# A change to a kernel

A Trainium2 kernel in raw Bass. Each change is traced through the code before it is run; then its result is given, and at the end why.

## The inputs

From the reference program:

~~~python
D_MODEL = 1024
BATCH = 1
SEQ = 256
DEPTH = 2
DEC_BATCH = 1
DEC_SEQ = 64
PAST_LEN = 512
CHUNK = 64
N_MLSTM_LAYERS = (DEPTH + 1) // 2
N_POOL_LAYERS = DEPTH // 2
MLSTM_HEADS = 4
MLSTM_HEAD_DIM = D_MODEL // MLSTM_HEADS
POOL_WINDOWS = (2, 4, 8, 16)
POOL_GROUP = D_MODEL // len(POOL_WINDOWS)
POOL_STATE = max(POOL_WINDOWS) - 1
N_MEM = 256
XATTN_HEADS = 4
XATTN_HEAD_DIM = D_MODEL // XATTN_HEADS
PEER_HEADS = 8
PEER_N_KEYS = 128
PEER_EXPERTS = PEER_N_KEYS * PEER_N_KEYS
PEER_QUERY_DIM = 256
PEER_HALF = PEER_QUERY_DIM // 2
PEER_TOPK = 16
PEER_BLOCK = 256
EPS = 1e-6
kernel_name = "streaming_mlstm_pool_peer_step"
F32 = jnp.float32
_drawn_inputs = setup_inputs
def setup_inputs(seed: int = 0) -> dict:
    key = jax.random.key(seed)
    ks = iter(jax.random.split(key, 40))
    D, H, dh = D_MODEL, MLSTM_HEADS, MLSTM_HEAD_DIM
    def nrm(shape, scale=1.0):
        return jax.random.normal(next(ks), shape, F32) * scale
    def gain(shape):
        return 1.0 + 0.02 * jax.random.normal(next(ks), shape, F32)
    return {
        "x_prompt": nrm((BATCH, SEQ, D)),
        "x_sample": nrm((DEC_BATCH, DEC_SEQ, D)),
        "state_mlstm_C": nrm((N_MLSTM_LAYERS, DEC_BATCH, H, dh, dh), 0.1),
        "state_mlstm_n": nrm((N_MLSTM_LAYERS, DEC_BATCH, H, dh), 0.1),
        "state_mlstm_m": nrm((N_MLSTM_LAYERS, DEC_BATCH, H)),
        "state_pool": nrm((N_POOL_LAYERS, DEC_BATCH, POOL_STATE, D)),
        "cache_mem_k": nrm((DEPTH, DEC_BATCH, N_MEM, XATTN_HEADS, XATTN_HEAD_DIM)),
        "cache_mem_v": nrm((DEPTH, DEC_BATCH, N_MEM, XATTN_HEADS, XATTN_HEAD_DIM)),
        "mem_prompt": nrm((BATCH, N_MEM, D)),
        "g_mix": gain((DEPTH, D)),
        "w_mlstm_in": nrm((N_MLSTM_LAYERS, D, 4 * D + 2 * H), D ** -0.5),
        "b_mlstm_i": nrm((N_MLSTM_LAYERS, H), 0.1),
        "b_mlstm_f": jnp.linspace(3.0, 6.0, H, dtype=F32)[None, :] + nrm((N_MLSTM_LAYERS, H), 0.1),
        "g_mlstm_head": gain((N_MLSTM_LAYERS, D)),
        "w_mlstm_out": nrm((N_MLSTM_LAYERS, D, D), D ** -0.5),
        "w_pool": nrm((N_POOL_LAYERS, len(POOL_WINDOWS), POOL_GROUP, POOL_GROUP), POOL_GROUP ** -0.5),
        "s_pool": gain((N_POOL_LAYERS, D)),
        "g_xattn": gain((DEPTH, D)),
        "g_mem": gain((DEPTH, D)),
        "w_xq": nrm((DEPTH, D, D), D ** -0.5),
        "w_xk": nrm((DEPTH, D, D), D ** -0.5),
        "w_xv": nrm((DEPTH, D, D), D ** -0.5),
        "w_xo": nrm((DEPTH, D, D), D ** -0.5),
        "g_ffn": gain((DEPTH, D)),
        "w_peer_q": nrm((DEPTH, D, PEER_HEADS * PEER_QUERY_DIM), D ** -0.5),
        "peer_keys": nrm((DEPTH, PEER_HEADS, 2, PEER_N_KEYS, PEER_HALF), PEER_HALF ** -0.5),
        "peer_u": nrm((DEPTH, PEER_EXPERTS, D), D ** -0.5),
        "peer_v": nrm((DEPTH, PEER_EXPERTS, D), PEER_HEADS ** -0.5),
        "g_final": gain((D,)),
    }
def setup_inputs(seed=0):
    import zlib
    import numpy as np
    out = dict(_drawn_inputs(seed))
    spreads = {}
    factors = {'s_pool': 2.821, 'g_xattn': 3.929, 'g_mem': 2.836, 'g_final': 2.733}
    for name, (base, spread) in spreads.items():
        noise = np.random.default_rng([zlib.crc32(name.encode()), seed]).standard_normal(out[name].shape)
        drawn = base * np.exp(spread * noise) if base else spread * noise
        out[name] = __import__('jax').numpy.asarray(drawn.astype(out[name].dtype))
    for name, factor in factors.items():
        out[name] = (out[name] * factor).astype(out[name].dtype)
    return out
~~~

## The kernel

This version passes the check below. Parts that the changes do not touch are left out, as marked.

~~~python
from contextlib import ExitStack
import numpy as np
import concourse.bass as bass
import concourse.mybir as mybir
F32, F32R, BF16, U32 = mybir.dt.float32, mybir.dt.float32r, mybir.dt.bfloat16, mybir.dt.uint32
ALU, ACT, AX = mybir.AluOpType, mybir.ActivationFunctionType, mybir.AxisListType
P = 128
D = 1024
KD = D // P
TOK = 320
TILES = ((0, 128), (128, 128), (256, 64))
NP_ = 256
NS = 64
H = 4
DH = D // H
VA = DH + 1
MEM = 256
PH = 8
HP = 2 * PH
NK = 128
TOPK = 16
SLOTS = PH * TOPK
NB = NK
LAG = 56
GB = 20
XU = 4
AHEAD = LAG - GB - XU
UV = (NB - LAG) // 8
GC = 16
NGC = TOK // GC
EPS = 1e-6
NEG = -1e30
POOLW = (2, 4, 8, 16)
POOLST = 15
STAGES = [
# ... lines 36 to 48 left out
DJ, AJ = {}, {}
# ... lines 50 to 54 left out
G_JOBS, U_JOB = (0, 1, 2, 4), 3
GB_UBANKS = (2, 3)
DBANKS = (2, 3, 4, 5)
ABANKS = (0, 1, 6, 7)
WEIGHTS = [("qk", 4), ("vo", 4), ("out", 2), ("memk0", 2), ("memv0", 2), ("xq0", 2), ("xo0", 2), ("pq0", 4),
           ("U0", 64), ("memk1", 2), ("memv1", 2), ("xq1", 2), ("xo1", 2), ("pq1", 4), ("U1", 64)]
WC = {}
# ... lines 62 to 65 left out
def job_after(name, local):
    if name == "qk" or name[:2] == "xq":
        return "d", DJ[name] + 4 * (local + 1)
    if name == "vo":
        return ("d", DJ["v"] + 3 * (local + 1)) if local < 2 else ("a", AJ["o"] + 3 * (local - 1))
    if name[:3] == "mem":
        return "d", DJ[name] + 2 * (local + 1)
    if name[:2] == "pq":
        return "a", AJ[name] + 4 * (local + 1)
    return "d", DJ[name] + 3 * (local + 1)
def by_feature(name):
    return name == "qk" or name[1] == "q"
SPLIT = {}
_lo = _used = 0
_prev = None
for _n, _k in WEIGHTS:
    if _n[0] == "U":
        SPLIT[_n, 0] = _lo, _used, _prev
        _lo, _used, _prev = _lo + 4 * NB, _used + 3 * NB, ("a", AJ["uv" + _n[1]] + NB - LAG)
        continue
    for _i in range(_k):
        SPLIT[_n, _i] = _lo, _used, _prev
        _lo, _used, _prev = _lo + 16, _used + (12 if by_feature(_n) else 15), job_after(_n, _i)
def split_base(l, block):
    return SPLIT[f"pq{l}", 0][0] + 4 * block
def used_base(l, block):
    return SPLIT[f"pq{l}", 0][1] + 3 * block
GAINS = ("mix0", "head", "mem0", "xn0", "fn0", "mix1", "spool", "mem1", "xn1", "fn1", "final")
NORMS = ("mix0", "xn0", "fn0", "mix1", "xn1", "fn1", "final")
def tri():
    return np.where(np.tril(np.ones((P, P), bool)), np.float32(0), np.float32(NEG)).astype(np.float32)
# ... lines 97 to 122 left out
    def __init__(self, eng, sem):
        self.eng, self.sem, self.n, self.i, self.per, self.base = eng, sem, 0, None, 0, 0
    def __call__(self, ins):
        self.n += 1
        ins.then_inc(self.sem, 1)
        self.eng.wait_ge(self.sem, self.n if self.i is None else self.i * self.per + self.n)
    def after(self, back):
        if self.n > back:
            self.eng.wait_ge(self.sem, self.n - back)
    def mark(self, ins):
        self.n += 1
        ins.then_inc(self.sem, 1)
    def restart(self):
        self.after(0)
        self.eng.sem_clear(self.sem)
        self.n = 0
    def loop(self, i, per):
        self.i, self.per, self.base = i, per, self.n
    def done(self, iterations):
        assert self.n - self.base == self.per, (self.n - self.base, self.per)
        self.n, self.i = self.base + iterations * self.per, None
def build(nc, t_in, t_out):
    with ExitStack() as ctx:
        def sb(name, cols, dt=F32):
            return ctx.enter_context(nc.sbuf_tensor(name, [P, cols], dt))
        def sem(name):
            return ctx.enter_context(nc.semaphore(name))
        g_dram = [nc.dram_tensor(f"gates_{l}", (NGC, P, NK // 8, 8 * GC), F32, kind="Internal").ap() for l in range(2)]
# ... lines 151 to 161 left out
        psum = ctx.enter_context(nc.psum_tensor("psum", [P, 8, 512], F32))
        def view(t, off, *dims):
            n = int(np.prod(dims))
            a = t[:, off:off + n]
            if len(dims) == 2:
                return a.rearrange("p (a b) -> p a b", b=dims[1])
            if len(dims) == 3:
                return a.rearrange("p (a b c) -> p a b c", b=dims[1], c=dims[2])
            if len(dims) == 4:
                return a.rearrange("p (a b c d) -> p a b c d", b=dims[1], c=dims[2], d=dims[3])
            return a
# ... lines 173 to 177 left out
        W = [view(w_ring, s * KD * 512, KD, 512) for s in range(2)]
# ... lines 179 to 266 left out
        top_ready, exp_ready, picked_ready, oh_ready = (
            sem(n) for n in ("top_ready", "exp_ready", "picked_ready", "oh_ready"))
        w_hi_ready, w_lo_ready, quarter_used = (sem(n) for n in ("w_hi_ready", "w_lo_ready", "quarter_used"))
        vhi_ready, v_split, p_split, v_summed, acc_emptied, acc_copied = (
            sem(n) for n in ("vhi_ready", "v_split", "p_split", "v_summed", "acc_emptied", "acc_copied"))
# ... lines 272 to 274 left out
        def at(i, per, n):
            return n if i is None else i * per + n
        filled_sem = {"d": d_filled, "a": a_filled}
        def chunk_quarter(name, local, i, q, part):
            raw = W[(WC[name] + local) % 2]
            if by_feature(name):
                return raw[:, 2 * q:2 * q + 2, bass.ds(i * P, P)], wq[:, q, part]
            return raw[:, i * 2 + q // 2, (q % 2) * 2 * P:(q % 2 + 1) * 2 * P], wq_row[:, q, part]
        def lower_group(eng, name, local, i):
            for q in range(4):
                raw, dst = chunk_quarter(name, local, i, q, 1)
                eng.wait_ge(w_hi_ready, i * 4 + (SPLIT[name, local][0] + q + 1))
                eng.tensor_tensor(dst, raw, chunk_quarter(name, local, i, q, 0)[1].bitcast(F32), ALU.subtract
                                  ).then_inc(w_lo_ready, 1)
        def quarter(block, m, q):
            return block[:, 2 * q:2 * q + 2, m * P:(m + 1) * P] if block.shape[-1] == 512 else block[:, m, 2 * q:2 * q + 2, :]
        def x_ready(norm, t):
            if norm == "mix0":
                return x_loaded[t], 16
            if norm in ("xn0", "xn1"):
                return (d_emptied, DJ["out"] + 4 + t) if norm == "xn0" else (pooled, 9 + t + 1)
            if norm in ("fn0", "fn1"):
                return d_emptied, DJ["xo" + norm[2]] + 4 + t
            l = 0 if norm == "mix1" else 1
            return (acc_emptied, 4 * l + 2 * t + 2) if t < 2 else (d_emptied, DJ[f"fold{l}"] + 2)
        @block.sync
        def _(sp):
            for k, (off, rows) in enumerate(TILES):
                src = t_in["x_prompt"][0, off:off + rows] if k < 2 else t_in["x_sample"][0]
                sp.dma_start(x[0:rows, k, :], src).then_inc(x_loaded[k], 16)
            flat = [(n, k) for n, cnt in WEIGHTS for k in range(cnt)]
            def chunk(stage, local, src):
                c = WC[stage] + local
                if c >= 2:
                    name, k = flat[c - 2]
                    sp.wait_ge(w_lo_ready, SPLIT[name, 0][0] + (16 * (k + 1) if name[0] != "U" else 8 * (k + 1)))
                    if name[0] == "U":
                        sp.wait_ge(v_split, NB * (int(name[1]) + 1))
                sp.dma_start(W[c % 2], src).then_inc(w_loaded[c % 2], 16)
            def stage(name, src):
                for k in range(src.shape[0]):
                    chunk(name, k, src[k])
            stage("qk", t_in["w_qk"])
            stage("vo", t_in["w_vo"])
            stage("out", t_in["w_out"])
            for l in range(2):
                if l == 0:
                    sp.wait_ge(state_stored, 64)
                else:
                    sp.wait_ge(p_split, NB)
                    sp.dma_start(wpool, t_in["w_pool"]).then_inc(pool_loaded, 16)
                    sp.dma_start(arena[:, 2048:4352], t_in["bands"]).then_inc(pool_loaded, 16)
                    sp.wait_ge(prefix_clear, 1)
                    sp.dma_start(u[NS:NS + POOLST, 2, :], t_in["state_pool"]).then_inc(prefix_loaded, 16)
                sp.dma_start(memx, t_in["mem_prompt"].rearrange("(b p) d -> p b d", p=P)).then_inc(mem_loaded, 16)
                chunk(f"memk{l}", 0, t_in["w_xk"][l][0])
                sp.dma_start(skT, t_in["cache_kT"][l].rearrange("(b p) m -> p b m", p=P)).then_inc(cache_loaded, 16)
                sp.dma_start(sv_, t_in["cache_v"][l].rearrange("(b p) d -> p b d", p=P)).then_inc(cache_loaded, 16)
                chunk(f"memk{l}", 1, t_in["w_xk"][l][1])
                stage(f"memv{l}", t_in["w_xv"][l])
                stage(f"xq{l}", t_in["w_xq"][l])
                stage(f"xo{l}", t_in["w_xo"][l])
                stage(f"pq{l}", t_in["w_pq"][l])
                U, V = t_in["peer_u"][l], t_in["peer_v"][l]
                for k in range(2):
                    sp.wait_ge(w_lo_ready, split_base(l, 4 * (3 + k)))
                    sp.dma_start(Ublk[k], U[k]).then_inc(w_loaded[k], 16)
                ubase = split_base(l, HP)
                with sp.Fori(0, (LAG - XU) // 4) as i:
                    for s in range(2):
                        sp.wait_ge(w_lo_ready, i * 16 + (ubase + 8 * (s + 1)))
                        sp.dma_start(Ublk[s], U[i * 2 + (2 + s)]).then_inc(w_loaded[s], 16)
                def u_load(i, q):
                    sp.wait_ge(w_lo_ready, i * 32 + (ubase + 4 * LAG + 8 * (q + 1)))
                    sp.dma_start(Ublk[q % 2], U[i * 4 + (LAG // 2 + 2 + q)]).then_inc(w_loaded[q % 2], 16)
                def v_load(i, q):
                    sp.wait_ge(v_split, i * 8 + (NB * l + 2 * q + 2))
                    sp.dma_start(v_raw[q % 2], V[i * 4 + (2 + q)]).then_inc(v_loaded[q % 2], 16)
                def g_load(i):
                    sp.wait_ge(p_split, i * 8 + NB * l)
                    sp.wait_ge(g_loaded, i * 16 + 16 * (16 * l + 1))
                    sp.dma_start(g_ring[:, (i + 1) % 2], g_dram[l][:, :, i + 1].rearrange("c j x -> j c x")
                                 ).then_inc(g_loaded, 16)
                def round_loads(i, u_chunks):
                    for q in range(4):
                        if q < u_chunks:
                            u_load(i, q)
                        v_load(i, q)
                sp.wait_ge(g_stored[0], 16 * (NGC // 2) * (l + 1))
                sp.dma_start(v_raw[0], V[0]).then_inc(v_loaded[0], 16)
                sp.wait_ge(g_stored[1], 16 * (NGC // 2) * (l + 1))
                sp.dma_start(g_ring[:, 0], g_dram[l][:, :, 0].rearrange("c j x -> j c x")).then_inc(g_loaded, 16)
                sp.dma_start(v_raw[1], V[1]).then_inc(v_loaded[1], 16)
                for s in range(2):
                    sp.wait_ge(w_lo_ready, ubase + 4 * (LAG - XU) + 8 * (s + 1))
                    sp.dma_start(Ublk[s], U[LAG // 2 + s]).then_inc(w_loaded[s], 16)
                sp.wait_ge(g_loaded, 16 * (16 * l + 1))
                sp.dma_start(g_ring[:, 1], g_dram[l][:, :, 1].rearrange("c j x -> j c x")).then_inc(g_loaded, 16)
                round_loads(0, 4)
                with sp.Fori(1, UV - 1) as i:
                    g_load(i)
                    round_loads(i, 4)
                g_load(UV - 1)
                round_loads(UV - 1, 2)
                with sp.Fori(UV, 15) as i:
                    g_load(i)
                    round_loads(i, 0)
                for q in range(2):
                    v_load(15, q)
        @block.gpsimd
        def _(pool):
            pool.dma_start(ident, t_in["constants"][:, 0:P]).then_inc(ident_loaded, 16)
            def gain_load(k):
                if k >= 2:
                    sm, v = {"mix0": (u_ready, 3), "head": (y_ready, 12), "mem0": (mu_ready, 2), "xn0": (u_ready, 6),
                             "fn0": (u_ready, 9), "mix1": (u_ready, 12), "spool": (pooled, 12),
                             "mem1": (mu_ready, 4), "xn1": (u_ready, 15)}[GAINS[k - 2]]
                    pool.wait_ge(sm, v)
                pool.dma_start(gain[:, k % 2], t_in["gains"][k].partition_broadcast(P)).then_inc(gain_loaded[k % 2], 16)
            gain_load(0)
            pool.dma_start(wg, t_in["w_gates"]).then_inc(mix_loaded, 16)
            pool.dma_start(b4[0:4, :], t_in["b_gates"]).then_inc(mix_loaded, 16)
            pool.wait_ge(init_done, 1)
            pool.dma_start(cst[:, P:], t_in["constants"][:, P:]).then_inc(tables_loaded, 16)
            pool.dma_start(m0c[:, 2, :], t_in["state_m"].partition_broadcast(P)).then_inc(mix_loaded, 16)
            pool.dma_start(C_aug, t_in["state_Cn"].rearrange("(b p) e -> p b e", p=P)).then_inc(mix_loaded, 16)
            gain_load(1)
            def lower_chunk(name, local, first=0):
                with pool.Fori(first, 4) as i:
                    lower_group(pool, name, local, i)
            for name in ("qk", "vo"):
                for c in range(4):
                    lower_chunk(name, c)
            gain_load(2)
            lower_group(pool, "out", 0, 0)
            pool.wait_ge(d_emptied, DJ["state"] + 16)
            for buf, out in ((C_new, "Cn_p"), (C_aug, "Cn_s")):
                pool.dma_start(t_out[out].rearrange("(b p) e -> p b e", p=P), buf).then_inc(state_stored, 16)
            pool.dma_start(t_out["m_p"], selev[0:1, H:2 * H]).then_inc(state_stored, 16)
            pool.dma_start(t_out["m_s"], selev[0:1, 3 * H:4 * H]).then_inc(state_stored, 16)
            lower_chunk("out", 0, 1)
            gain_load(3)
            lower_chunk("out", 1)
            for l in range(2):
                if l == 0:
                    gain_load(4)
                else:
                    pool.wait_ge(u_ready, 12)
                    pool.dma_start(t_out["pool_p"], u[P - POOLST:P, 1, :]).then_inc(pool_stored, 16)
                    pool.dma_start(t_out["pool_s"], u[NS - POOLST:NS, 2, :]).then_inc(pool_stored, 16)
                    gain_load(7)
                    gain_load(8)
                    gain_load(9)
                pool.wait_ge(d_emptied, DJ[f"memk{l}"] + 4)
                pool.dma_start(t_out["mem_k"][l].rearrange("(b p) d -> p b d", p=P), mk).then_inc(mem_stored, 16)
                pool.wait_ge(d_emptied, DJ[f"memv{l}"] + 4)
                pool.dma_start(t_out["mem_v"][l].rearrange("(b p) d -> p b d", p=P), mv_).then_inc(mem_stored, 16)
                for c in range(2):
                    lower_chunk(f"xq{l}", c)
                pool.wait_ge(d_filled, DJ[f"sc{l}"] + 12)
                pool.dma_start(keysT, t_in["peer_keys"][l]).then_inc(keys_loaded, 16)
                for c in range(2):
                    lower_chunk(f"xo{l}", c)
                if l == 0:
                    gain_load(5)
                    gain_load(6)
                else:
                    gain_load(10)
                def lower_parts(i, per, block, raw, m):
                    for q in range(4):
                        pool.wait_ge(w_hi_ready, at(i, 4 * per, split_base(l, block) + q + 1))
                        pool.tensor_tensor(wq[:, q, 1], quarter(raw, m, q), wq[:, q, 0].bitcast(F32), ALU.subtract
                                           ).then_inc(w_lo_ready, 1)
                with pool.Fori(0, 2) as i:
                    for m in range(8):
                        lower_parts(i, 8, m, W[(WC[f"pq{l}"] + m // 4) % 2], m % 4)
                with pool.Fori(0, AHEAD // 4) as i:
                    for r in range(4):
                        lower_parts(i, 4, HP + r, Ublk[r // 2], r % 2)
                def store_gates(i, r):
                    pool.wait_ge(a_emptied, i * 20 + (AJ[f"gb{l}"] + 5 * r + 5))
                    pool.dma_start(g_dram[l][i * 4 + r], g_stage[r % 2].rearrange("p (a b) t -> p a (b t)", b=8)
                                   ).then_inc(g_stored[r % 2], 16)
                for r in range(4):
                    lower_parts(None, 0, HP + AHEAD + r, Ublk[r // 2], r % 2)
                    if r:
                        store_gates(0, r - 1)
                with pool.Fori(1, 5) as i:
                    for r in range(4):
                        lower_parts(i, 4, HP + AHEAD + r, Ublk[r // 2], r % 2)
                        store_gates(i if r else i - 1, (r - 1) % 4)
                store_gates(4, 3)
                with pool.Fori(0, (NB - LAG + XU) // 4) as i:
                    for r in range(4):
                        lower_parts(i, 4, HP + LAG - XU + r, Ublk[r // 2], r % 2)
            for t, (off, rows) in enumerate(TILES):
                pool.wait_ge(u_ready, 18 + t + 1)
                dst = t_out["y_p"][off:off + rows] if t < 2 else t_out["y_s"]
                pool.dma_start(dst, u[0:rows, t, :]).then_inc(y_stored, 16)
            pool.wait_ge(y_stored, 48)
            pool.wait_ge(mem_stored, 64)
            pool.wait_ge(pool_stored, 32)
            pool.wait_ge(state_stored, 64)
        @block.tensor
        def _(pe):
            def d_bank(n, i=None, per=0):
                if i is None:
                    if n >= 4:
                        pe.wait_ge(d_emptied, n - 3)
                else:
                    assert per % 4 == 0 and n >= 4
                    pe.wait_ge(d_emptied, i * per + (n - 3))
                return psum[:, DBANKS[n % 4], :]
            def a_bank(n, i=None, per=0):
                if i is None:
                    if n >= 4:
                        pe.wait_ge(a_emptied, n - 3)
                else:
                    assert per % 4 == 0 and n >= 4
                    pe.wait_ge(a_emptied, i * per + (n - 3))
                return psum[:, ABANKS[n % 4], :]
            def transposes(stage, src, tiles, n_ready, ready, first=0):
                n = DJ[stage]
                for t, (off, rows) in enumerate(tiles):
                    pe.wait_ge(ready, n_ready + t + 1)
                    for q in range(2):
                        bank = d_bank(n)
                        for b in range(4):
                            last = pe.transpose(bank[:, b * P:b * P + rows], src(t, rows, 4 * q + b), ident[0:rows, 0:rows])
                        last.then_inc(d_filled, 1)
                        n += 1
            def u_transposes(stage, norm):
                transposes(stage, lambda t, rows, b: u[0:rows, t, b * P:(b + 1) * P], TILES, 3 * norm, u_ready)
            def split_block(i, per, base, bank, filled=a_filled, quarters=range(4)):
                for q in quarters:
                    pe.wait_ge(w_lo_ready, at(i, 4 * per, base + q + 1))
                    for kk in range(2):
                        k = 2 * q + kk
                        hi, lo = wq[:, q, 0, kk, :], wq[:, q, 1, kk, :]
                        pe.matmul(bank[:, 0:TOK], hi, uT_hi[:, k, :], start=k == 0, stop=False)
                        pe.matmul(bank[:, 0:TOK], hi, uT_lo[:, k, :], start=False, stop=False)
                        last = pe.matmul(bank[:, 0:TOK], lo, uT_hi[:, k, :], start=False, stop=k == KD - 1)
                    last.then_inc(quarter_used if q < 3 else filled, 1)
            def feature_major(name, n_chunks):
                def pair(i):
                    for m in range(8):
                        split_block(i, 8, SPLIT[name, 0][0] + 4 * m, d_bank(DJ[name] + m, i, 8), d_filled)
                if n_chunks == 2:
                    pair(None)
                else:
                    with pe.Fori(0, n_chunks // 2) as i:
                        pair(i)
            def token_major(stage, name, local, tiles, bank_of=d_bank, filled=d_filled, jobs=DJ, base=0):
                banks = [None] * len(tiles)
                for r in range(16):
                    k, n = r // 2, r % 2
                    pe.wait_ge(w_lo_ready, SPLIT[name, local][0] + r + 1)
                    w_hi, w_lo = wq_row[:, r % 4, 0], wq_row[:, r % 4, 1]
                    for t, (off, rows) in enumerate(tiles):
                        if r == 0:
                            banks[t] = bank_of(jobs[stage] + base + t)
                        out = banks[t][0:rows, n * 2 * P:(n + 1) * 2 * P]
                        hi, lo = uT_hi[:, k, off:off + rows], uT_lo[:, k, off:off + rows]
                        for a, (lhs, rhs) in enumerate(((hi, w_hi), (hi, w_lo), (lo, w_hi))):
                            last = pe.matmul(out, lhs, rhs, start=r == 0 and a == 0, stop=k == KD - 1 and a == 2,
                                             skip_group_check=True)
                        if r == 15:
                            last.then_inc(filled, 1)
                    if r < 15:
                        last.then_inc(quarter_used, 1)
            pe.wait_ge(ident_loaded, 16)
            u_transposes("mixn0", 0)
            pe.wait_ge(d_emptied, DJ["mixn0"] + 6)
            feature_major("qk", 4)
            pe.wait_ge(u32_ready, 1)
            pe.wait_ge(mix_loaded, 64)
            for g in range(2):
                bank = d_bank(DJ["gates"] + g)
                for k in range(KD):
# ... lines 554 to 590 left out
            def mix_job(h, k):
                return DJ["mix"] + (5 * h + (0 if k == 0 else k + (1 if h < H - 1 else 0)) if k == 0 or h < H - 1
                                    else 5 * h + k)
            def mix_order():
                n = DJ["mix"]
                for h in range(H + 1):
                    if h < H:
                        yield n, h, 0
                        n += 1
                    if h >= 1:
                        for k in range(1, 5):
                            yield n, h - 1, k
                            n += 1
# ... lines 604 to 648 left out
            def memory(l):
                mt = ((0, P), (P, P))
                transposes(f"memT{l}", lambda t, rows, b: u[0:rows, t, b * P:(b + 1) * P], mt, 2 * l, mu_ready)
                pe.wait_ge(d_emptied, DJ[f"memT{l}"] + 4)
                for c in range(2):
                    token_major(f"memk{l}", f"memk{l}", c, mt, base=2 * c)
                for c in range(2):
                    token_major(f"memv{l}", f"memv{l}", c, mt, base=2 * c)
                pe.wait_ge(d_emptied, DJ[f"memk{l}"] + 4)
                for j in range(4):
                    bank = d_bank(DJ[f"memkT{l}"] + j)
                    for b in range(2):
                        for t in range(2):
                            last = pe.transpose(bank[:, b * MEM + t * P:b * MEM + (t + 1) * P],
                                                mk[:, t, (2 * j + b) * P:(2 * j + b + 1) * P], ident)
                    last.then_inc(d_filled, 1)
# ... lines 665 to 797 left out
        def _(act):
            step = Chain(act, act_step)
            def norm_stats(norm, index, extra=()):
                for sm, v in extra:
                    act.wait_ge(sm, v)
                for t, (off, rows) in enumerate(TILES):
                    sm, v = x_ready(norm, t)
                    act.wait_ge(sm, v)
                    step(act.activation(u[0:rows, t, :], x[0:rows, t, :], ACT.Square, accum_out=ss[0:rows, t:t + 1]))
                    act.activation(std[0:rows, t:t + 1], ss[0:rows, t:t + 1], ACT.Sqrt, bias=eps_c[0:rows, :], scale=1.0 / D
                                   ).then_inc(std_ready, 1)
# ... lines 809 to 819 left out
            def upper_chunk(name, local, part):
                base, used, prev = SPLIT[name, local]
                def group(i):
                    for q in range(4):
# ... lines 824 to 843 left out
            def upper(name, *local):
                for c in local:
                    upper_chunk(name, c, 0)
                    upper_chunk(name, c, 1)
            def output_gate(c):
                for t, (off, rows) in enumerate(TILES):
                    n = AJ["o"] + 3 * c + t
                    act.wait_ge(a_filled, n + 1)
                    act.activation(u[0:rows, t, c * 512:(c + 1) * 512], psum[0:rows, ABANKS[n % 4], :], ACT.Sigmoid
                                   ).then_inc(a_emptied, 1)
# ... lines 854 to 864 left out
            def log_weights(h):
                for t, (off, rows) in enumerate(TILES):
                    a, z = ((0, 128), (128, 384), (384, 448))[t]
                    act.activation(wts[0:rows, h, a:z], wts[0:rows, h, a:z], ACT.Exp, bias=negm[0:rows, t, h:h + 1]
                                   ).then_inc(w_ready, 1)
# ... lines 870 to 901 left out
            def memory(l):
                upper(f"memk{l}", 0, 1)
                norm_stats(f"xn{l}", 1 + 3 * l, extra=((d_filled, DJ[f"memT{l}"] + 4),))
                upper(f"memv{l}", 0, 1)
            def peer(l):
                def upper_parts(i, per, block, raw, m, load, prev_job, prev_filled=a_filled, quarters=range(4)):
                    if load is not None and 0 in quarters:
                        c = load[1]
                        act.wait_ge(w_loaded[c % 2], at(i, load[0], 16 * (c // 2 + 1)))
                    for q in quarters:
                        if q < 3:
                            act.wait_ge(quarter_used, at(i, 3 * per, used_base(l, block) - 2 + q))
                        else:
                            act.wait_ge(prev_filled, at(i, prev_job[0], prev_job[1] + 1))
                        act.activation(wq[:, q, 0], quarter(raw, m, q), ACT.Copy).then_inc(w_hi_ready, 1)
                def upper_pq(m, prev):
                    c = WC[f"pq{l}"] + m // 4
                    upper_parts(None, 0, m, W[c % 2], m % 4, (0, c) if m % 4 == 0 else None, (0, prev),
                                d_filled if m == 0 else a_filled)
                def upper_u(i, per, r, at_block, prev, prev_per, quarters=range(4)):
                    b = at_block + r
                    upper_parts(i, per, HP + b, Ublk[(b // 2) % 2], b % 2,
                                (4 * per, WC[f"U{l}"] + b // 2) if b % 2 == 0 else None, (prev_per, prev),
                                quarters=quarters)
# ... lines 926 to 968 left out
                def vhi(i, r):
                    if r % 2 == 0:
                        act.wait_ge(v_loaded[(r // 2) % 2], i * 32 + 16 * (32 * l + r // 4 + 1))
                    act.wait_ge(v_summed, i * 8 + ((NB + 2) * l + r + 1))
                    act.activation(vhl[:, r % 2, 0, :], v_raw[(r // 2) % 2][:, r % 2, :], ACT.Copy).then_inc(vhi_ready, 1)
                def uv_round(i, last=False):
                    for r in range(8):
                        n = AJ[f"uv{l}"] + r
                        vhi(i, r)
                        if not (last and r == 7):
                            upper_u(i, 8, r + 1, LAG, n, 8)
                        act.wait_ge(a_filled, i * 8 + (n + 1))
                        act.wait_ge(p_split, i * 8 + (NB * l + r + 1))
                        act.activation(act8[:, i % (LAG // 8), r, :], psum[:, r % 2, 0:TOK], ACT.Gelu).then_inc(a_emptied, 1)
# ... lines 983 to 1001 left out
        def _(dve):
            step = Chain(dve, dve_step)
            row_step = Chain(dve, dve_row_step)
            def full(n, i=None, per=0):
                dve.wait_ge(d_filled, n + 1 if i is None else i * per + (n + 1))
                return psum[:, DBANKS[n % 4], :]
            def scale_rows(norm, index, gidx):
                dve.wait_ge(gain_loaded[gidx % 2], 16 * (gidx // 2 + 1))
                for t, (off, rows) in enumerate(TILES):
                    dve.wait_ge(std_ready, 3 * index + t + 1)
                    step(dve.reciprocal(rstd[0:rows, t:t + 1], std[0:rows, t:t + 1]))
                    dve.scalar_tensor_tensor(out=u[0:rows, t, :], in0=x[0:rows, t, :], scalar=rstd[0:rows, t:t + 1],
                                             in1=gain[0:rows, gidx % 2, :], op0=ALU.mult, op1=ALU.mult).then_inc(u_ready, 1)
            def empty_transposes(stage, tiles):
                jobs = [(off, rows, q) for off, rows in tiles for q in range(2)]
                def operands(k):
                    off, rows, q = jobs[k]
                    bank = psum[:, DBANKS[(DJ[stage] + k) % 4], :].rearrange("p (b c) -> p b c", c=P)[:, :, 0:rows]
                    return bank, uT_hi[:, 4 * q:4 * q + 4, off:off + rows], uT_lo[:, 4 * q:4 * q + 4, off:off + rows]
                for k in range(len(jobs) + 1):
                    if k < len(jobs):
                        full(DJ[stage] + k)
                        bank, hi, _ = operands(k)
                        step.mark(dve.tensor_copy(hi, bank))
                    if k:
                        step.after(1 if k < len(jobs) else 0)
                        bank, hi, lo = operands(k - 1)
                        dve.tensor_tensor(lo, bank, hi.bitcast(F32), ALU.subtract).then_inc(d_emptied, 1)
            def add_to_x(stage, halves=(0, 1)):
                for c in halves:
                    for t, (off, rows) in enumerate(TILES):
                        dst = x[0:rows, t, c * 512:(c + 1) * 512]
                        dve.tensor_tensor(dst, full(DJ[stage] + 3 * c + t)[0:rows, :], dst, ALU.add).then_inc(d_emptied, 1)
# ... lines 1035 to 1066 left out
                    bank = full(DJ["v"] + 3 * c + t)
                    dve.tensor_copy(v_aug[0:rows, t, 2 * c:2 * c + 2, 0:DH], bank[0:rows, :].rearrange("p (h e) -> p h e", e=DH)
                                    ).then_inc(d_emptied, 1)
            dve.wait_ge(tables_loaded, 16)
            bank = full(DJ["cols"])
            step(dve.tensor_copy(br[:, 0:2, :], bank[:, 0:16].rearrange("p (t c) -> p t c", c=8)))
            dve.tensor_copy(br[0:NS, 2, :], bank[0:NS, 16:24]).then_inc(d_emptied, 1)
            dve.wait_ge(d_emptied, DJ["cols"] + 1)
            for h in range(H):
                bank = full(DJ["rb"] + h)
                b0, b1, b2 = br[:, 0, h:h + 1], br[:, 1, h:h + 1], br[0:NS, 2, h:h + 1]
                dve.scalar_tensor_tensor(out=wts[:, h, 0:128], in0=bank[:, 0:128], scalar=b0, in1=tri_m, op0=ALU.add, op1=ALU.add)
                dve.tensor_scalar(wts[:, h, 128:256], bank[:, 0:128], b1, None, ALU.add)
                dve.scalar_tensor_tensor(out=wts[:, h, 256:384], in0=bank[:, 128:256], scalar=b1, in1=tri_m, op0=ALU.add, op1=ALU.add)
                dve.scalar_tensor_tensor(out=wts[0:NS, h, 384:448], in0=bank[0:NS, NP_:TOK], scalar=b2, in1=tri_m[0:NS, 0:NS],
                                         op0=ALU.add, op1=ALU.add).then_inc(d_emptied, 1)
            dve.wait_ge(d_emptied, DJ["rb"] + H)
            for h in range(H):
                for t, (off, rows) in enumerate(TILES):
                    a, z = ((0, 128), (128, 384), (384, 448))[t]
                    ins = dve.tensor_reduce(rmax[0:rows, t, h:h + 1], wts[0:rows, h, a:z], AX.X, ALU.max)
            step(ins)
            step(dve.tensor_tensor(inter, br[:, :, 0:H], m0c, ALU.add))
            step(dve.tensor_copy(bm[:, :, 0:H], br[:, :, 0:H]))
            step(dve.tensor_tensor(bm[:, :, H:2 * H], rmax, inter, ALU.max))
            step(dve.tensor_tensor(idiff, inter, bm[:, :, H:2 * H], ALU.subtract))
            dve.tensor_scalar(negm, bm[:, :, H:2 * H], -1.0, None, ALU.mult).then_inc(m_ready, 1)
            dve.wait_ge(gain_loaded[1], 16)
            for c in range(2):
                dve.wait_ge(a_emptied, AJ["o"] + 3 * (c + 1))
                for t, (off, rows) in enumerate(TILES):
                    dst = u[0:rows, t, c * 512:(c + 1) * 512]
                    ins = dve.tensor_tensor(dst, dst, gain[0:rows, 1, c * 512:(c + 1) * 512], ALU.mult)
            step(ins)
            bank = full(DJ["sel"])
            dve.tensor_copy(selev, bank[:, 0:16]).then_inc(d_emptied, 1)
            dve.wait_ge(d_emptied, DJ["sel"] + 1)
            se = selev.rearrange("p (g a h) -> p g a h", g=2, a=2)
            step(dve.tensor_tensor(blm, se[:, :, 0, :], se[:, :, 1, :], ALU.subtract))
            step(dve.tensor_tensor(wsarg[:, 0:2, :], br[:, 0:2, H:2 * H], blm[:, 0:1, :].to_broadcast([P, 2, H]), ALU.add))
            step(dve.tensor_tensor(wsarg[:, 2, :], br[:, 2, H:2 * H], blm[:, 1, :], ALU.add))
            dve.tensor_tensor(garg, blm[:, 1, :], m0c[:, 2, :], ALU.add).then_inc(ws_arg, 1)
            for h in range(H):
                for t, (off, rows) in enumerate(TILES):
                    a, z = ((0, 128), (128, 384), (384, 448))[t]
                    bank = full(DJ["qkt"] + 3 * h + t)
                    dve.wait_ge(w_ready, 3 * h + t + 1)
                    dve.scalar_tensor_tensor(out=wts[0:rows, h, a:z], in0=bank[0:rows, 0:z - a], scalar=DH ** -0.5,
                                             in1=wts[0:rows, h, a:z], op0=ALU.mult, op1=ALU.mult).then_inc(d_emptied, 1)
            n = DJ["ktok"]
            dve.wait_ge(ws_ready, 2)
            for t, (off, rows) in enumerate(TILES):
                for q in range(2):
                    bank = full(n)
                    for hh in range(2):
                        h = 2 * q + hh
                        ins = dve.tensor_scalar(kw[0:rows, t, h * DH:(h + 1) * DH], bank[0:rows, hh * DH:(hh + 1) * DH],
                                                wscol[0:rows, t, h:h + 1], DH ** -0.5, ALU.mult, ALU.mult)
                    ins.then_inc(d_emptied, 1)
                    n += 1
            def head_stats(h):
                for t, (off, rows) in enumerate(TILES):
                    step.mark(dve.bn_stats(bnst[0:rows, 4 * t + h, :], hn[0:rows, t, h, 0:DH]))
            dve.wait_ge(mexp_ready, 2)
            n = DJ["mix"]
            for hh in range(H + 1):
                if hh < H:
                    bank = full(n)
                    dve.tensor_copy(swT[:, hh % 2, 0:384], bank[:, 0:384])
                    dve.tensor_copy(swT[0:NS, hh % 2, 384:448], bank[0:NS, 384:448]).then_inc(d_emptied, 1)
                    n += 1
                if hh >= 1:
                    h = hh - 1
                    for t in range(2):
                        dve.tensor_copy(hn[:, t, h, :], full(n)[:, 0:VA]).then_inc(d_emptied, 1)
                        n += 1
                    dve.tensor_scalar(qc_tmp[0:NS, h % 2, :], full(n)[0:NS, 0:VA], ainter[0:NS, 2, h:h + 1], None, ALU.mult
                                      ).then_inc(d_emptied, 1)
                    n += 1
                    dve.wait_ge(d_emptied, n)
                    dve.tensor_tensor(hn[0:NS, 2, h, :], full(n)[0:NS, 0:VA], qc_tmp[0:NS, h % 2, :], ALU.add).then_inc(d_emptied, 1)
                    n += 1
                    if h:
                        head_stats(h - 1)
            dve.wait_ge(d_emptied, n)
            head_stats(H - 1)
            step(dve.scalar_tensor_tensor(out=rinv, in0=hn[:, :, :, DH], scalar=-1.0, in1=hn[:, :, :, DH], op0=ALU.mult, op1=ALU.max))
            step(dve.tensor_tensor(rinv, rinv, emneg, ALU.max))
            step(dve.reciprocal(rinv, rinv))
            for t, (off, rows) in enumerate(TILES):
                for h in range(H):
                    ins = dve.bn_aggr(mv[0:rows, t, h, :], bnst[0:rows, 4 * t + h, :])
            step(ins)
            step(dve.tensor_tensor(sdev, mv[:, :, :, 1], rinv, ALU.mult))
            dve.tensor_tensor(sdev, sdev, rinv, ALU.mult).then_inc(var_ready, 1)
            dve.wait_ge(sdev_ready, 1)
            step(dve.reciprocal(srec, sdev))
            step(dve.tensor_tensor(srec, srec, rinv, ALU.mult))
            dve.scalar_tensor_tensor(out=nmean, in0=mv[:, :, :, 0], scalar=-1.0, in1=srec, op0=ALU.mult, op1=ALU.mult
                                     ).then_inc(norm_ready, 1)
            for t, (off, rows) in enumerate(TILES):
                for h in range(H):
                    y = hn[0:rows, t, h, 0:DH]
                    dve.wait_ge(z_ready, 4 * t + h + 1)
                    dve.tensor_tensor(y, y, u[0:rows, t, h * DH:(h + 1) * DH], ALU.mult).then_inc(y_ready, 1)
            def memory_rows(l):
                gidx = 2 if l == 0 else 7
                dve.wait_ge(gain_loaded[gidx % 2], 16 * (gidx // 2 + 1))
                for t in range(2):
                    dve.wait_ge(mstd_ready, 2 * l + t + 1)
                    step(dve.reciprocal(mrstd[:, t:t + 1], mstd[:, t:t + 1]))
                    dve.scalar_tensor_tensor(out=u[:, t, :], in0=memx[:, t, :], scalar=mrstd[:, t:t + 1], in1=gain[:, gidx % 2, :],
                                             op0=ALU.mult, op1=ALU.mult).then_inc(mu_ready, 1)
            empty_transposes("yT", TILES)
            for b in range(KD):
                dve.tensor_copy(C_new[:, b, :], full(DJ["state"] + b)[:, 0:VA]).then_inc(d_emptied, 1)
            for b in range(KD):
                dve.scalar_tensor_tensor(out=C_aug[:, b, :], in0=C_aug[:, b, :], scalar=gstate[:, b // 2:b // 2 + 1],
                                         in1=full(DJ["state"] + KD + b)[:, 0:VA], op0=ALU.mult, op1=ALU.add
                                         ).then_inc(d_emptied, 1)
            add_to_x("out", (0,))
            memory_rows(0)
            add_to_x("out", (1,))
            def memory(l):
                order = [(f"memk{l}", 0, mk), (f"memk{l}", 1, mk), (f"memv{l}", 0, mv_), (f"memv{l}", 1, mv_)]
                lower_group(dve, f"memk{l}", 0, 0)
                empty_transposes(f"memT{l}", ((0, P), (P, P)))
                for k, (name, c, dst) in enumerate(order):
                    with dve.Fori(1, 4) as i:
                        lower_group(dve, name, c, i)
                    if k < 3:
                        lower_group(dve, order[k + 1][0], order[k + 1][1], 0)
                    else:
                        scale_rows(f"xn{l}", 1 + 3 * l, 3 if l == 0 else 8)
                    for t in range(2):
                        dve.tensor_copy(dst[:, t, c * 512:(c + 1) * 512], full(DJ[name] + 2 * c + t)).then_inc(d_emptied, 1)
                for j in range(4):
                    dve.tensor_copy(mkT[:, 2 * j:2 * j + 2, :], full(DJ[f"memkT{l}"] + j).rearrange("p (b m) -> p b m", m=MEM)
                                    ).then_inc(d_emptied, 1)
            def attend(l, norm):
                empty_transposes(f"xn{l}", TILES)
                for m in range(8):
                    dve.tensor_copy(qT[:, m, :], full(DJ[f"xq{l}"] + m)[:, 0:TOK]).then_inc(d_emptied, 1)
                def normalise(j):
                    rows = TILES[j % 3][1]
                    dve.wait_ge(d_emptied, DJ[f"sc{l}"] + j + 1)
                    step(dve.reciprocal(rinv_p[0:rows, j:j + 1], rsum[0:rows, j:j + 1]))
                    dve.tensor_scalar(probs[0:rows, j, :], probs[0:rows, j, :], rinv_p[0:rows, j:j + 1], None, ALU.mult
                                      ).then_inc(p_ready, 1)
                for j in range(3 * H):
                    rows = TILES[j % 3][1]
                    n = DJ[f"sc{l}"] + j
                    step(dve.tensor_reduce(nmx[0:rows, j:j + 1], full(n)[0:rows, 0:MEM], AX.X, ALU.max))
                    dve.tensor_scalar(nmx[0:rows, j:j + 1], nmx[0:rows, j:j + 1], -DH ** -0.5, None, ALU.mult).then_inc(mx_ready, 1)
                    if j >= 2:
                        normalise(j - 2)
                normalise(3 * H - 2)
                normalise(3 * H - 1)
                for n, h, k in av_order(l):
                    if k < 2:
                        dve.tensor_copy(probsT[:, h % 2, k, :], full(n)[:, 0:TOK]).then_inc(d_emptied, 1)
                    else:
                        b, bank = 2 * h + k - 2, full(n)[:, 0:TOK]
                        step(dve.tensor_copy(uT_hi[:, b, :], bank))
                        dve.tensor_tensor(uT_lo[:, b, :], bank, uT_hi[:, b, :].bitcast(F32), ALU.subtract).then_inc(d_emptied, 1)
                add_to_x(f"xo{l}")
            def best16(r, values):
                def each(op):
                    for t, (off, rows) in enumerate(TILES):
                        row_step.after(2)
                        row_step.mark(op(t, rows))
                each(lambda t, rows: dve.max(v16[0:rows, r, t, 0:8], values[0:rows, t, :]))
                each(lambda t, rows: dve.max_index(i16[0:rows, r, t, 0:8], v16[0:rows, r, t, 0:8], values[0:rows, t, :]))
                n = values.shape[-1]
                each(lambda t, rows: dve.match_replace(spare[0:rows, t, 0:n], v16[0:rows, r, t, 0:8], values[0:rows, t, :],
                                                       -3.0e38))
                each(lambda t, rows: dve.max(v16[0:rows, r, t, 8:16], spare[0:rows, t, 0:n]))
                each(lambda t, rows: dve.max_index(i16[0:rows, r, t, 8:16], v16[0:rows, r, t, 8:16], spare[0:rows, t, 0:n]))
            def choose(l):
                with dve.Fori(0, HP // 4) as i:
                    for r in range(4):
                        row_step.after(15)
                        bank = full(DJ[f"pq{l}"] + r, i, 4)[:, 0:3 * P].rearrange("p (t n) -> p t n", n=P)
                        row_step.mark(dve.tensor_copy(cur[:, r % 2, 0:2, :], bank[:, 0:2, :]))
                        row_step.mark(dve.tensor_copy(cur[0:NS, r % 2, 2, :], bank[0:NS, 2, :]))
                        row_step.after(0)
                        dve.sem_inc(d_emptied, 1)
                        best16(r, cur[:, r % 2])
                    row_step.after(0)
                    row_step.mark(dve.tensor_copy(sval[:, bass.ds(i * 4, 4)], v16))
                    row_step.mark(dve.tensor_copy(sidx[:, bass.ds(i * 4, 4)], i16))
                    row_step.restart()
                sv2 = sval.rearrange("p (h a) t k -> p h a t k", a=2)
                si2 = sidx16.rearrange("p (h a) t k -> p h a t k", a=2)
                with dve.Fori(0, PH) as i:
                    for t, (off, rows) in enumerate(TILES):
                        row_step.mark(dve.tensor_tensor(cand[0:rows, t, :].rearrange("p (a b) -> p a b", b=TOPK),
                                                        sv2[0:rows, i, 0, t, :].unsqueeze(2).to_broadcast([rows, TOPK, TOPK]),
                                                        sv2[0:rows, i, 1, t, :].unsqueeze(1).to_broadcast([rows, TOPK, TOPK]),
                                                        ALU.add))
                    best16(0, cand)
                    row_step.after(0)
                    row_step.mark(dve.tensor_copy(top[:, i], v16[:, 0]))
                    row_step.mark(dve.tensor_copy(tpos.bitcast(U32)[:, i], i16[:, 0]))
                    row_step.restart()
                for t, (off, rows) in enumerate(TILES):
                    gate = picked[0:rows, t, 2, :].rearrange("p (h k) -> p h k", k=TOPK)
                    dve.tensor_tensor(gate, top[0:rows, :, t, :], top[0:rows, :, t, 0:1].to_broadcast([rows, PH, TOPK]),
                                      ALU.subtract).then_inc(top_ready, 1)
                for t in range(3):
                    bits = cand.bitcast(U32)[:, t, :].rearrange("p (a h k) -> p a h k", a=2, k=TOPK)
                    tp = tpos.bitcast(U32)[:, :, t, :]
                    dve.tensor_scalar(bits[:, 0], tp, 4, None, ALU.logical_shift_right)
                    ins = dve.tensor_scalar(bits[:, 1], tp, 15, None, ALU.bitwise_and)
                step(ins)
                dve.tensor_copy(iota16, iota[:, 0:TOPK])
                dve.tensor_copy(sidx16, sidx)
                step(dve.tensor_copy(pij, cand.bitcast(U32).rearrange("p t (a h k) -> p t a h k", a=2, k=TOPK)))
                for t, (off, rows) in enumerate(TILES):
                    shape = [rows, 4, TOPK, TOPK]
                    for a in range(2):
                        for q in range(2):
                            hs = slice(4 * q, 4 * q + 4)
                            ins = dve.tensor_tensor(eq[0:rows, q], pij[0:rows, t, a, hs, :].unsqueeze(3).to_broadcast(shape),
                                                    iota16[0:rows].unsqueeze(1).unsqueeze(1).to_broadcast(shape),
                                                    ALU.is_equal)
                        step(ins)
                        for q in range(2):
                            hs = slice(4 * q, 4 * q + 4)
                            ins = dve.tensor_tensor(eq[0:rows, q], eq[0:rows, q],
                                                    si2[0:rows, hs, a, t, :].unsqueeze(2).to_broadcast(shape), ALU.mult)
                        step(ins)
                        for q in range(2):
                            hs = slice(4 * q, 4 * q + 4)
                            out = picked[0:rows, t, a, :].rearrange("p (h k) -> p h k", k=TOPK)[:, hs, :]
                            ins = dve.tensor_reduce(out, eq[0:rows, q], AX.X, ALU.add)
                        step(ins)
            def peer(l, norm):
                scale_rows(f"fn{l}", norm, 4 if l == 0 else 9)
                empty_transposes(f"fn{l}", TILES)
                step(dve.memset(v16, 0.0))
                step(dve.memset(i16.bitcast(F32), 0.0))
                choose(l)
                for t, (off, rows) in enumerate(TILES):
                    dve.wait_ge(exp_ready, 3 * l + t + 1)
                    gate = picked[0:rows, t, 2, :].rearrange("p (h k) -> p h k", k=TOPK)
                    step(dve.tensor_reduce(sume[0:rows, t, 0:PH], gate, AX.X, ALU.add))
                    step(dve.reciprocal(sume[0:rows, t, PH:2 * PH], sume[0:rows, t, 0:PH]))
                    dve.tensor_tensor(gate, gate, sume[0:rows, t, PH:2 * PH].unsqueeze(2).to_broadcast([rows, PH, TOPK]), ALU.mult
                                      ).then_inc(picked_ready, 1)
                for t, (off, rows) in enumerate(TILES):
                    bank = full(DJ[f"slot{l}"] + t)[:, 0:3 * P].rearrange("p (a c) -> p a c", c=P)
                    dve.tensor_copy(slots[:, :, off:off + rows], bank[:, :, 0:rows]).then_inc(d_emptied, 1)
# ... lines 1320 to 1391 left out
def av_order(l):
    n = DJ[f"av{l}"]
    for h in range(H + 1):
        for k in ((0, 1) if h < H else ()):
            yield n, h, k
            n += 1
        for k in ((2, 3) if h >= 1 else ()):
            yield n, h - 1, k
            n += 1
def av_pt_done(l, h):
    return max(n for n, hh, k in av_order(l) if hh == h and k < 2) + 1
PQ_ORDER = [("q", 0)] + [x for m in range(7) for x in (("q", m + 1), ("s", m))] + [("s", 7)]
OUTPUTS = {"y_p": (NP_, D), "y_s": (NS, D), "Cn_p": (D, VA), "m_p": (1, H), "pool_p": (POOLST, D),
           "mem_k": (2, MEM, D), "mem_v": (2, MEM, D), "Cn_s": (D, VA), "m_s": (1, H), "pool_s": (POOLST, D)}
def chunks(w):
    return np.ascontiguousarray(w.reshape(KD, P, -1, 512).transpose(2, 1, 0, 3))
# ... lines 1408 to 1432 left out
def results(r):
    def state(cn, m):
        return (cn[:, 0:DH].reshape(1, 1, H, DH, DH), cn[:, DH].reshape(1, 1, H, DH), m.reshape(1, 1, H))
    return (r["y_p"].reshape(1, NP_, D), r["y_s"].reshape(1, NS, D), *state(r["Cn_p"], r["m_p"]),
            r["pool_p"].reshape(1, 1, POOLST, D), r["mem_k"].reshape(2, 1, MEM, H, DH), r["mem_v"].reshape(2, 1, MEM, H, DH),
            *state(r["Cn_s"], r["m_s"]), r["pool_s"].reshape(1, 1, POOLST, D))
def kernel(**inputs):
    import concourse.bacc as bacc
    from concourse.bass_utils import run_bass_kernel_spmd
    nc = bacc.Bacc("TRN2", target_bir_lowering=False, num_devices=1)
    arrays = layout(inputs)
    t_in = {k: nc.dram_tensor(k, v.shape, F32, kind="ExternalInput").ap() for k, v in arrays.items()}
    t_out = {k: nc.dram_tensor(k, shape, F32, kind="ExternalOutput").ap() for k, shape in OUTPUTS.items()}
    build(nc, t_in, t_out)
    r = run_bass_kernel_spmd(nc, [arrays], core_ids=[0])
    return results(r.results[0])
~~~

## The check

Each version is built for the chip and then run in the instruction-level simulator with its race detector on. The run must end, and the outputs must be finite and agree with the reference within bounds. A version can fail by a data race, a semaphore race, a deadlock, NaN or inf, wrong values, a read of memory that it has not written, or a refusal by the build. The simulator fills memory that was never written with NaN and refuses most reads of bytes that still belong to an earlier tile.

## Change 1, to the kernel above

~~~diff
--- before.py
+++ after.py
@@ -425,6 +425,7 @@
                     gain_load(7)
                     gain_load(8)
                     gain_load(9)
+                lower_group(pool, f"memk{l}", 0, 0)
                 pool.wait_ge(d_emptied, DJ[f"memk{l}"] + 4)
                 pool.dma_start(t_out["mem_k"][l].rearrange("(b p) d -> p b d", p=P), mk).then_inc(mem_stored, 16)
                 pool.wait_ge(d_emptied, DJ[f"memv{l}"] + 4)
@@ -1189,8 +1190,8 @@
             add_to_x("out", (1,))
             def memory(l):
                 order = [(f"memk{l}", 0, mk), (f"memk{l}", 1, mk), (f"memv{l}", 0, mv_), (f"memv{l}", 1, mv_)]
-                lower_group(dve, f"memk{l}", 0, 0)
                 empty_transposes(f"memT{l}", ((0, P), (P, P)))
+                dve.wait_ge(w_lo_ready, SPLIT[f"memk{l}", 0][0] + 4)
                 for k, (name, c, dst) in enumerate(order):
                     with dve.Fori(1, 4) as i:
                         lower_group(dve, name, c, i)
~~~

### Trace

1. Hunks.
   - Hunk 1: the Pool queue gains `lower_group(pool, f"memk{l}", 0, 0)` after `gain_load(4)` (l=0) or `gain_load(9)` (l=1), and before the wait for the `mem_k` store. It touches `W[WC % 2]`, `wq_row[:, 0..3, 0/1]`, `w_hi_ready` and `w_lo_ready`.
   - Hunk 2: the DVE queue loses that same group, along with its four `w_hi_ready` waits. After `empty_transposes(memT)` it gains `dve.wait_ge(w_lo_ready, SPLIT[f"memk{l}", 0][0] + 4)`.

2. Operands. "memk0" is not `by_feature`, so i=0 reads `raw[:, q // 2, ...]` at 256 columns and writes `wq_row[:, q, 1]`. All are in SBUF. The Trainium skill's PSUM page bars GpSimd only from PSUM, and none is touched. `lower_group(pool, "out", 0, 0)` already uses the same form with an integer i. Legal.

3. Count of increments. Let B = `SPLIT["memk0",0][0]`. "qk" and "vo" give 8 chunks of 16 = 128, and "out" gives 32 more, so B=160. Pool takes `w_lo_ready` 161..164. The DVE's `Fori(1, 4)` gives 12 more, 165..176. Chunk total 16, as before. PE's r=0..3 wait for 161..164, and r=4 waits for 165.

4. Can Pool and DVE increments mix? Pool's earlier increments ("out") precede in its own queue. The DVE starts group 1 only after `w_lo_ready >= 164`, so all four Pool increments have landed. In the other direction, `xq0` on Pool follows `pool.wait_ge(d_emptied, DJ["memv0"] + 4)`, behind the matmuls that needed every DVE part. For l=1 the previous increments are U0's, all on Pool: 5 + 1 + 5 - 1 + 19 loops, where AHEAD=32 gives 8 trips, then 4 blocks, 4 trips, and 19 trips of four: 32+4+16+76=128 blocks. The gap is closed at both ends.

5. Does Pool overwrite a lo quarter that PE still reads? Each write waits for `w_hi_ready` B+q+1, that is 161, 162, 163, 164. ACT's waits inside `upper_chunk` are partly left out, but these same increments guarded the DVE's write to the same bytes, and they carry ACT's knowledge of `quarter_used` and `job_after`. PE's reads of lo and hi of one quarter end at the same increment. The old DVE copy also stood behind `add_to_x("out", (1,))`. Did that protect anything else? It kept the counts apart, which Pool's own order now does for "out".

6. Raw buffer: does SP reload W too soon? `chunk` waits for `SPLIT + 16*(k+1)`, 176 for memk0. Value 176 needs the DVE's 12, which follow Pool's 4. Pool's read therefore precedes the reload. The load precedes ACT's hi copy, which Pool has waited for.

7. Deadlock, l=0. Before the new call Pool waits for `(mu_ready, 2)`. That comes from `memory_rows(0)`, which on the DVE stands ahead of `memory(0)` and needs `mstd_ready`; `mem_stats` is partly left out, but the old DVE order also needed it before lowering memk0. `memory_rows(0)` follows `add_to_x("out", (0,))`, and Pool has lowered both "out" chunks before it waits. Then Pool lowers and PE transposes memT0. The DVE empties four banks, waits for 164, and enters the loop. PE waits for `d_emptied` memT+4, supplied before the DVE's new wait. No cycle.

8. Deadlock, l=1. Pool waits for `u_ready` 12, `pooled` 12 and `mu_ready` 4. Can any of them sit behind memk1's lowering? PE's memT1 transposes need `mu_ready` 4, and the DVE empties them before its new wait, so `memory_rows(1)` must come ahead of `memory(1)`'s wait. `pooled` 12 gates `norm_stats("xn1")`, and ACT runs that after all of `upper("memk1")`. The printed `memory` bodies on ACT and DVE contain no `pooled` increment before it, so it belongs to earlier work that is left out. `u_ready` 12 is mix1, earlier still. No cycle shows.

9. What went with the removed `w_hi_ready` waits? Only `empty_transposes` now runs without them. It writes `uT_hi`/`uT_lo`, last read by PE's matmuls. `full(DJ["memT"] + k)` waits for a PE transpose issued after those matmuls, and the Trainium skill's tensor page says matmuls complete in program order. Every later DVE write, `mk` included, is behind the new wait, which inherits ACT's progress through Pool.

10. Neighbours on Pool. `gain_load` and the pool-state stores are issued before the new call. The `mem_k` store follows under its unchanged `d_emptied` wait, and mk's drain does not depend on it. Port contention with the DVE costs time only.

11. Weighing. The riskiest access is Pool's lo write and `w_lo_ready` increments beside the DVE's. `dve.wait_ge(w_lo_ready, SPLIT[f"memk{l}", 0][0] + 4)` orders them, and Pool's `w_hi_ready` waits guard the bytes. What remains open is the left-out placement of `pooled` and `mem_stats`. The forecast is a pass.

Verdict before the run: it passes the check (chance of passing: 90 in 100).

### Result

The version passed the check.

## Why change 1 passed

A near version failed with a semaphore race:

~~~text
SemaphoreRace: DVE (I-14686) increments semaphore 155:w_lo_ready from 164 to 165 and is not ordered after PE (I-4239)'s wait for it >= 162, which can be met by Pool (I-1272) (incremented it to 162) and also by this update: on hardware the wait may pass after either.
~~~

From that version to this one:

~~~diff
--- before.py
+++ after.py
@@ -1192,4 +1192,5 @@
                 order = [(f"memk{l}", 0, mk), (f"memk{l}", 1, mk), (f"memv{l}", 0, mv_), (f"memv{l}", 1, mv_)]
                 empty_transposes(f"memT{l}", ((0, P), (P, P)))
+                dve.wait_ge(w_lo_ready, SPLIT[f"memk{l}", 0][0] + 4)
                 for k, (name, c, dst) in enumerate(order):
                     with dve.Fori(1, 4) as i:
~~~

The fragile place is `w_lo_ready`, which both Pool and DVE raise within the same chunk. For memk0 the base is 64 + 64 + 32 = 160. Pool adds 161 to 164 and DVE's `Fori(1, 4)` adds 165 to 176. PE waits for these by bare count.

In the near version, DVE's first increment was held only by `dve.wait_ge(w_hi_ready, ...)` at 165. That proves ACT's progress, not that all four of Pool's low parts were written. The message states the consequence: PE's wait for `>= 162` can be met by Pool's increment or by DVE's. If DVE's increment stood in for a late Pool increment, PE could read `wq_row[:, 1, 1]` before Pool wrote it. That outcome is inferred, not run.

`dve.wait_ge(w_lo_ready, SPLIT[f"memk{l}", 0][0] + 4)` requires 164. Only Pool can supply the four increments above 160, so every PE wait up to 164 is already satisfiable before DVE adds one. Before the change DVE issued all 16 itself, in its own order. The deciding rule, for a `>=` wait still to be met by increments of 1: an increment that the wait did not count must be ordered after the wait, or after the increments that the wait counted. At the other end, Pool's `xq` lowering follows its wait for `DJ[f"memv{l}"] + 4`.

On a chip. No chip run of this version is shown, and a pass in the simulator leaves that open.

The trace in hindsight. The forecast was right. Step 4 decided it: DVE begins group 1 "only after `w_lo_ready >= 164`", so Pool's four increments have landed. Two slips did no harm. Step 4's "5 + 1 + 5 - 1 + 19 loops" gives 29; the four-block passes number 8 + 1 + 4 + 19 = 32, and its 128 blocks are correct. Step 10's "mk's drain does not depend on it" is false: DVE's copies into `mk` need PE's matmuls, which wait for Pool's 161 to 164; Pool issues those before the store's wait, so no cycle follows. Steps 5, 7 and 8 rested on left-out lines of `upper_chunk`, `mem_stats` and the `pooled` increments. The pass settles those doubts for the simulator.

To carry over. When part of a run of increments on one counting semaphore moves to another engine, check that the second engine's increments are ordered after the first engine's, as a wait for the first engine's last count does, or after the waits that count those; the wait on a different semaphore, here `w_hi_ready`, did not supply that order.
